# A change to a kernel

A Trainium2 kernel in raw Bass. Each change is traced through the code before it is run; then its result is given, and at the end why.

## The inputs

From the reference program:

~~~python
D_MODEL = 1024
BATCH = 1
SEQ = 512
DEPTH = 1
GRID_W = 64
CTX_LEN = 256
N_MIX_GROUPS = 4
D_GROUP = D_MODEL // N_MIX_GROUPS
D_MIX = N_MIX_GROUPS * D_GROUP
A_HEADS = 4
A_QK = 32
A_V = D_GROUP // A_HEADS
Q_BLOCK = 128
ROPE_BASE = 10000.0
B_HEADS = 4
B_DIM = D_GROUP // B_HEADS
WIN_R = 8
WIN_C = 16
POOL_SIZES = (2, 4, 8, 16)
POOL_CH = D_GROUP // len(POOL_SIZES)
HY_CH = D_GROUP
HY_ORDER = 2
HY_SHORT = 3
HY_BANDS = 16
HY_EMB = 1 + 2 * HY_BANDS
HY_HIDDEN = 64
HY_SIN_FREQ = 1.0
HY_MIN_DECAY = math.log(1e-2) / 1.5
HY_MAX_DECAY = math.log(1e-2) / 0.3
D_IN = 2 * A_HEADS * 2 * A_QK + A_HEADS * A_V + 3 * B_HEADS * B_DIM + D_GROUP + (HY_ORDER + 1) * HY_CH
N_EXPERTS = 16
N_EXPERT_GROUPS = 4
TOPK_GROUPS = 1
TOP_K = 2
D_EXPERT = 512
EPS = 1e-6
F32 = jnp.float32
ATTN_HEADS = 8
KV_HEADS = 2
Q_PER_KV = ATTN_HEADS // KV_HEADS
HEAD_DIM = 64
D_ATTN = ATTN_HEADS * HEAD_DIM
D_KV = KV_HEADS * HEAD_DIM
WINDOW = 128
BLOCK = 128
NUM_BUCKETS = 32
D_SSM = 512
def setup_inputs(seed=0):
    out = dict(first_inputs(seed))
    for name, value in second_inputs(seed + 1).items():
        if name != "x":
            out[name + "_2"] = value
    return out
def setup_inputs(seed=0):
    import zlib
    import numpy as np
    out = dict(_drawn_inputs(seed))
    spreads = {}
    factors = {'a_lambda': 8.0,
     'b_rpb': 8.0,
     'norm_gain_2': 8.0,
     'b_gate_2': 8.0,
     'attn_sink_2': 8.0,
     'rel_bias_table_2': 3.624,
     'ssm_a_re_2': 64.0,
     'ssm_a_im_2': 47.6,
     'ssm_log_dt_2': 49.744,
     'ssm_b_re_2': 64.0,
     'ssm_b_im_2': 64.0,
     'ssm_c_re_2': 64.0,
     'ssm_c_im_2': 64.0,
     'b_glu_2': 39.57}
    for name, (base, spread) in spreads.items():
        noise = np.random.default_rng([zlib.crc32(name.encode()), seed]).standard_normal(out[name].shape)
        drawn = base * np.exp(spread * noise) if base else spread * noise
        out[name] = jnp.asarray(drawn.astype(out[name].dtype))
    for name, factor in factors.items():
        out[name] = (out[name] * factor).astype(out[name].dtype)
    return out
~~~

## The kernel

This version passes the check below. Parts that the changes do not touch are left out, as marked.

~~~python
from contextlib import ExitStack
import math
import numpy as np
import concourse.bass as bass
from concourse import mybir
F32 = mybir.dt.float32
F32R = mybir.dt.float32r
ALU = mybir.AluOpType
ACT = mybir.ActivationFunctionType
AX_X = mybir.AxisListType.X
P = 128
D = 1024
KD = D // P
T = 512
C = 256
TC = T + C
QT = T // P
KT = TC // P
# ... lines 19 to 21 left out
PSLOTS = 4
# ... lines 23 to 28 left out
GRID_W = 64
WIN_R, WIN_C = 8, 16
# ... lines 31 to 36 left out
EXPERTS, EGROUPS, PER_GROUP = 16, 4, 4
DE = 512
PICKS = 2
OVER_MAX = (PICKS * T - 1) // P
# ... lines 41 to 108 left out
        key = SECOND_CONV[turn[1]]
# ... lines 110 to 142 left out
        for n, (key, engine) in enumerate(units):
# ... lines 144 to 209 left out
def two_blocks(nc, xT_d, ctxT_d, slabs_d, vec_d, row_d, small_d, tab_d, bias_b_d, moe_d, g_bias_d, ssm_B_d,
# ... lines 211 to 213 left out
    with ExitStack() as ctx:
# ... lines 215 to 221 left out
        def sem(name):
            return ctx.enter_context(nc.semaphore(name))
        PS = ctx.enter_context(nc.psum_tensor("PS", [P, 2 * PSLOTS, 512], F32))
# ... lines 225 to 230 left out
        ident = sb("ident", [P, P])
# ... lines 232 to 245 left out
        arena = sb("arena", [P, 26640 + 1056 + 512])
        mixT = hT[:, :, 0:T]
        hT_flat = hT[:].rearrange("p k t -> p (k t)")
        def region(start, shape):
            n = int(np.prod(shape))
            assert start + n <= arena.shape[1], (start, shape)
            names = "abcd"[:len(shape)]
            flat = arena[:, start:start + n]
            if len(shape) == 1:
                return flat
            return flat.rearrange(f"p ({' '.join(names)}) -> p {' '.join(names)}",
                                  **{c: s for c, s in zip(names, shape)})
# ... lines 258 to 337 left out
        gain_diag, shift_diag, shift_rows = region(4096, [KD, P]), region(5120, [KD, P]), region(6144, [D])
        rt_tab = region(26816, [P + 2 * EXPERTS + OVER_MAX + QT + P])
        rt_sums, rt_w, rt_shift = region(27115, [T]), region(27627, [KD, 32]), region(27883, [KD, EXPERTS])
        rt_logit, rt_const, rt_rstd = region(28011, [QT, EXPERTS]), region(28075, [EXPERTS]), region(28091, [QT])
        sq_2 = region(22720, [KD, T])
        shift_hi_lo, root_hi_lo, eps_t = region(5120, [D]), region(22096, [T]), region(28095, [1])
        gsq_32, sum_rows = post[:, 0].rearrange("p (k c) -> p k c", k=KD), rstd[:, 0:T]
# ... lines 345 to 351 stand in the diff
        moe_w_hi = [region(8192, [SLAB]), region(22720, [SLAB]), region(0, [SLAB])]
# ... lines 353 to 359 stand in the diff
        rk_at = region(17600, [3, PICKS, QT])
        rk_expert = region(17632, [LIST])
        rk_le = region(17664, [OVER_MAX, EXPERTS])
        rk_min = region(17800, [QT])
        rk_where = region(17824, [2, PICKS, QT])
        pick_pad = region(7968, [QT + 1 + QT, EXPERTS])
        pick = pick_pad[:, QT:2 * QT]
        row_i = region(17900, [PICKS, QT]).bitcast(I32)
# ... lines 368 to 376 left out
        rt_e = region(7392, [16, 4])
# ... lines 378 to 433 left out
        def as_float(x):
            return rounded(x).bitcast(F32)
# ... lines 436 to 475 left out
        s_filled = sem("s_filled")
# ... lines 477 to 525 left out
        s_y_clear = sem("s_y_clear")
# ... lines 527 to 539 left out
        s_w3x = sem("s_w3x")
# ... lines 541 to 544 left out
        s_moe_y = sem("s_moe_y")
        s_y_act = sem("s_y_act")
        s_rows = sem("s_rows")
        s_back = [sem(f"s_back{t}") for t in range(QT)]
        s_moe_sum = sem("s_moe_sum")
# ... lines 550 to 555 stand in the diff
        s_prep_pb, s_prep_ca, s_prep_ed = sem("s_prep_pb"), sem("s_prep_ca"), sem("s_prep_ed")
        s_out_pb, s_out_ca, s_out_ed = sem("s_out_pb"), sem("s_out_ca"), sem("s_out_ed")
        s_ed = sem("s_ed")
        s_uperm = sem("s_uperm")
        s_gmax = sem("s_gmax")
# ... lines 561 to 593 left out
        def bank(key, half):
            return PS[:, 2 * U.slot(key) + half, :]
        def both(key):
            s = U.slot(key)
            return PS[:, 2 * s:2 * s + 2, :].rearrange("p a b -> p (a b)")
# ... lines 599 to 604 left out
        def filled(eng, key):
            eng.wait_ge(s_filled, U.full(key))
# ... lines 607 to 618 left out
        def _(sp):
            sp.dma_start(vec[:], vec_d).then_inc(s_small, 16)
            sp.dma_start(row[:], row_d[:, 0:ROW["f_b3"][0]]).then_inc(s_small, 16)
            sp.dma_start(ident[:], small_d["ident"]).then_inc(s_small, 16)
            sp.dma_start(ada_sel[:], tab_d["ada_sel"]).then_inc(s_small, 16)
            sp.dma_start(z_emb[0:HY_EMB, :], tab_d["z_emb"]).then_inc(s_filt_in, 16)
# ... lines 625 to 635 left out
            def load_gate(m):
# ... lines 637 to 640 left out
                cols = slice(2048 * (m % 2), 2048 * (m % 2) + 2048)
# ... lines 642 to 647 left out
            sp.dma_start(decay, tab_d["decay"]).then_inc(s_decay_in, 16)
            for n in range(1, 3):
                load(n)
            sp.dma_start(fwd, tab_d["fwd"]).then_inc(s_fwd_in, 16)
# ... lines 652 to 656 left out
            sp.dma_start(tie_t[:], tab_d["tie"]).then_inc(s_tie_in, 16)
# ... lines 658 to 660 left out
            sp.dma_start(rope, tab_d["rope"]).then_inc(s_rope_in, 16)
            sp.dma_start(rot, tab_d["rot"]).then_inc(s_rope_in, 16)
# ... lines 663 to 665 left out
            sp.dma_start(inv, tab_d["inv"]).then_inc(s_inv_in, 16)
# ... lines 667 to 670 left out
            sp.dma_start(fwd, tab_d["fwd"]).then_inc(s_fwd_in, 16)
            def stack(to, of, parts):
                for h in range(2):
                    for c in range(2):
                        rows = slice(64 * h + 32 * c, 64 * h + 32 * c + 32)
                        for b in parts:
                            sp.dma_start(as_float(to[32 * b:32 * b + 32, 2 * h + c:2 * h + c + 5:4]),
                                         as_float(of[rows])).then_inc(s_stack, 16)
            sp.wait_ge(s_qk_hi, 1)
            stack(q_4, q_hi_a, (0, 2))
            sp.wait_ge(s_qk_lo, 1)
            stack(q_4, q_lo_a, (1, 3))
            sp.wait_ge(s_qk_hi, 2)
# ... lines 684 to 690 stand in the diff
            for n in range(N_BEFORE_OUT, N_BEFORE_MOE):
                load(n)
            read(sp, ("inv", 1, 1))
            sp.dma_start(pool_w, small_d["pool_w"]).then_inc(s_pool_in, 16)
            sp.dma_start(pool_inv, tab_d["pool_inv"]).then_inc(s_pool_in, 16)
# ... lines 696 to 710 left out
            sp.dma_start(rt_tab, tab_d["route"]).then_inc(s_route_in, 16)
# ... lines 712 to 715 left out
            for t in range(QT):
                read(sp, ("h_tr", t))
                sp.dma_start(stream_rows[P * t:P * t + P], h_rows[:, t]).then_inc(s_rows, 16)
            sp.wait_ge(s_route, 1)
            tiles = sp.value_load(tiles_i[0:1, 0:1], min_val=0, max_val=OVER_MAX) + EXPERTS
            def expert_of(j):
                return sp.value_load(expert_i[0:1, bass.ds(j, 1)], min_val=0, max_val=EXPERTS - 1)
            def load_w1_w3(j):
                e = expert_of(j)
                sp.wait_ge(s_moe_lo[0], 2 * j)
                sp.dma_start(ring[:, 0], moe_d[bass.ds(3 * e, 1)].rearrange("a p c -> p (a c)")).then_inc(s_moe_w[0], 16)
                sp.wait_ge(s_moe_lo[1], 2 * j)
                sp.dma_start(ring[:, 1], moe_d[bass.ds(3 * e + 1, 1)].rearrange("a p c -> p (a c)")).then_inc(s_moe_w[1], 16)
            def load_w2(j):
                e = expert_of(j)
                sp.wait_ge(s_moe_lo[2], 2 * j)
                sp.dma_start(ring[:, 2], moe_d[bass.ds(3 * e + 2, 1)].rearrange("a p c -> p (a c)")).then_inc(s_moe_w[2], 16)
# ... lines 733 to 739 left out
            sp.wait_ge(s_moe_lo[0], 2 * tiles)
            sp.dma_start(ring[:, 0], moe_d[bass.ds(3 * last + 2, 1)].rearrange("a p c -> p (a c)")).then_inc(s_moe_w[0], 16)
            sp.wait_ge(s_moe_lo[1], 2 * tiles)
            load(N_BEFORE_MOE)
            sp.wait_ge(s_moe_lo[2], 2 * tiles - 2)
            load(N_BEFORE_MOE + 1)
            sp.wait_ge(s_moe_lo[2], 2 * tiles)
            load(N_BEFORE_MOE + 2)
            sp.wait_ge(s_moe_y, tiles)
# ... lines 749 to 812 left out
        def _(pool):
# ... lines 814 to 832 left out
            for q in range(Q_SSM):
# ... lines 834 to 842 left out
                pool.dma_start(prep_at(q, "D"), prep_D.rearrange("p a b -> p (a b)")).then_inc(s_out_ed, 16)
            pool.wait_ge(s_qk_hi, 3)
            nc.gpsimd.tensor_tensor(rounded(q_lo_b), q_b.rearrange("p j (i c) -> p j i c", c=256), as_float(q_hi_b),
                                    ALU.subtract).then_inc(s_qk_lo, 1)
            pool.wait_ge(s_qk_hi, 4)
            nc.gpsimd.tensor_tensor(rounded(k_lo_b), k_b, as_float(k_hi_b), ALU.subtract).then_inc(s_qk_lo, 1)
# ... lines 849 to 853 left out
            for level, half in enumerate((1, 1, 2, 4)):
# ... lines 855 to 865 left out
                rows = slice(64 * half_of, 64 * half_of + 64)
# ... lines 867 to 870 left out
                nc.gpsimd.tensor_tensor(pool_d[rows, group, :], pool_d[rows, group, :],
                                        pool_u[rows, group, POOL_PAD:POOL_PAD + T], ALU.subtract).then_inc(s_pool_d, 1)
# ... lines 873 to 875 left out
            tiles = pool.value_load(tiles_i[0:1, 0:1], min_val=0, max_val=OVER_MAX) + EXPERTS
            def take(at_):
                pool.indirect_dma_start(out=taken, out_offset=None, in_=stream_rows,
                                        in_offset=bass.IndirectOffsetOnAxis(ap=at_, axis=0)).then_inc(s_taken, 16)
            pool.wait_ge(s_rows, 16 * QT)
            pool.wait_ge(s_list, 1)
            take(tokens_i[:, 0:1])
            with pool.Fori(0, tiles) as j:
                pool.wait_ge(s_taken_tr, j + 1)
                pool.wait_ge(s_taken, 16 * j + 16)
                nc.gpsimd.tensor_copy(tile_i, tokens_i[:, bass.ds(j + 1, 1)]).then_inc(s_tile_i, 1)
# ... lines 887 to 893 stand in the diff
                for side, to in enumerate((moe_y, moe_hi)):
                    pool.indirect_dma_start(out=to[:, t], out_offset=None, in_=y_rows,
                                            in_offset=bass.IndirectOffsetOnAxis(ap=row_i[:, side, t:t + 1], axis=0)
                                            ).then_inc(s_back[t], 16)
            filled(pool, ("n4",))
# ... lines 899 to 902 left out
            def load_rotations(q):
                pool.dma_start(ssm_E.rearrange("p a b c -> p (a b c)"), prep_at(q, "E")).then_inc(s_ed, 16)
                pool.dma_start(ssm_D.rearrange("p a b -> p (a b)"), prep_at(q, "D")).then_inc(s_ed, 16)
# ... lines 906 to 940 left out
        def _(act):
            steps = [0]
            def then(ins):
                steps[0] += 1
                ins.then_inc(s_act, 1)
                act.wait_ge(s_act, steps[0])
# ... lines 947 to 950 left out
            def ada_copy(j):
# ... lines 952 to 954 left out
                nc.scalar.activation(ada_row, bank(("ada", j), 0), ACT.Copy).then_inc(s_act_read, 1)
# ... lines 956 to 969 left out
            def spectrum(f):
                filled(act, ("spec", f))
                nc.scalar.activation(spec[:, f].rearrange("p a b -> p (a b)"), both(("spec", f)),
                                     ACT.Copy).then_inc(s_act_read, 1)
# ... lines 974 to 992 left out
            def copy_unit(key, dst, src, scale=1.0):
                filled(act, key)
                nc.scalar.activation(dst, src, ACT.Copy, scale=scale).then_inc(s_act_read, 1)
# ... lines 996 to 1035 left out
            nc.scalar.activation(rounded(q_hi_a), q_a, ACT.Copy).then_inc(s_qk_hi, 1)
            act.wait_ge(s_conv, 6)
            copy_unit(("u_tr", 0), hy_tm.rearrange("p a b -> p (a b)"), both(("u_tr", 0)))
            nc.scalar.activation(rounded(k_hi_a), by_256(k_a), ACT.Copy).then_inc(s_qk_hi, 1)
            act.wait_ge(s_lam, 1)
            nc.scalar.activation(lam[:, 2:4], lam[:, 0:2], ACT.Exp).then_inc(s_lam_e, 1)
            def out_tr(a, qt):
                key = (a, "ot", qt)
                filled(act, key)
                first = 0 if a == "a" else 2
                nc.scalar.activation(mixT[:, first:first + 2, P * qt:P * qt + P],
                                     bank(key, 0)[:, 0:2 * P].rearrange("p (a b) -> p a b", a=2),
                                     ACT.Copy).then_inc(s_act_read, 1)
            def mix_high(k):
                nc.scalar.activation(rounded(halves(mix_hi[:, k])), mix_plain(k), ACT.Copy).then_inc(s_op_hi, 1)
            def wo_high(n):
# ... lines 1052 to 1054 left out
                nc.scalar.activation(rounded(wo_hi(n)), wo_weights(n), ACT.Copy).then_inc(s_w_a_hi, 1)
# ... lines 1056 to 1069 left out
            def high_b(i):
                if i == 9:
                    act.wait_ge(s_stack, 16 * 32)
                    read(act, ("bk_ctx",))
                    nc.scalar.activation(rounded(q_hi_b), q_b.rearrange("p j (i c) -> p j i c", c=256),
                                         ACT.Copy).then_inc(s_qk_hi, 1)
                if i == 11:
                    filled(act, ("fwd", 1, QT - 1))
                    nc.scalar.activation(rounded(k_hi_b), k_b, ACT.Copy).then_inc(s_qk_hi, 1)
            n = QT * HEADS
            for a in ("a", "b"):
                base = 0 if a == "a" else 2 * n
                for turn in turns(a, n):
# ... lines 1083 to 1100 left out
                    elif turn[0] == "t":
# ... lines 1102 to 1106 left out
                        nc.scalar.activation(probT_a if a == "a" else probT_b, both(key)[:, 0:TC], ACT.Copy).then_inc(s_act_read, 1)
# ... lines 1108 to 1120 left out
                    elif turn[0] == "ot_a":
                        filled(act, key)
                        nc.scalar.activation(mixT[:, 0:2], both(key).rearrange("p (a b) -> p a b", a=2),
                                             ACT.Copy).then_inc(s_act_read, 1)
# ... lines 1125 to 1136 left out
            for out, scale in ((shift_diag, mod[:, 24:32, 0]), (gain_diag, gain2[:])):
                for k in range(KD):
                    ins = nc.scalar.activation(out[:, k], ident[:], ACT.Copy, scale=scale[:, k:k + 1])
# ... lines 1140 to 1143 left out
            nc.scalar.activation(rounded(shift_hi_lo), shift_rows, ACT.Copy, scale=ada_sel[:, 0:1]).then_inc(s_shift, 1)
            copy_unit(("rc",), rt_const, bank(("rc",), 0)[:, 0:EXPERTS])
            wo_high(4)
            def moe_high(n, j, again=True):
                act.wait_ge(s_moe_w[n], 16 * j + 16)
                if again:
                    act.wait_ge((s_w1x, s_w3x, s_moe_y)[n], j)
                for c in range(2):
                    cols = slice(2048 * c, 2048 * c + 2048)
                    nc.scalar.activation(rounded(moe_w_hi[n][:, cols]), ring[:, n, cols], ACT.Copy).then_inc(s_moe_hi[n], 1)
# ... lines 1154 to 1163 left out
            nc.scalar.activation(rt_sums[32:64], bank(("rs",), 0)[32:64], ACT.Sqrt, scale=1.0 / D,
                                 bias=eps_t[32:64]).then_inc(s_act_read, 1)
            read(act, ("rs",))
            for n in range(2):
                nc.scalar.activation(rounded(root_hi_lo[32 * n:32 * n + 32]), rt_sums[32:64], ACT.Copy).then_inc(s_shift, 1)
            act.wait_ge(s_logit, 1)
            nc.scalar.activation(rt_score, rt_score, ACT.Exp).then_inc(s_exp_r, 1)
            act.wait_ge(s_rstd_r, 1)
            for t in range(QT):
                copy_unit(("h_tr", t), h_rows[:, t], both(("h_tr", t)), rt_rstd[:, t:t + 1])
            moe_high(1, 0, False)
# ... lines 1175 to 1189 stand in the diff
                                     ACT.Copy).then_inc(s_moe_gT_hi, 1)
            def moe_tile(j, behind):
                act.wait_ge(s_taken_tr, j + 1)
                if behind >= 1:
                    act.wait_ge(s_w3x, j)
                nc.scalar.activation(rounded(taken_hi.rearrange("p a b -> p (a b)")),
                                     PS[:, 2:4, :].rearrange("p a b -> p (a b)"), ACT.Copy).then_inc(s_taken_hi, 1)
                if behind >= 2:
                    moe_high(0, j)
                if behind >= 2:
                    moe_y_out(j - 2)
# ... lines 1201 to 1205 left out
                nc.scalar.activation(moe_s, PS[:, 0, :], ACT.Silu).then_inc(s_silu_m, 1)
                if behind == 0:
                    moe_high(0, j + 1)
                if behind >= 1:
                    gT_high(j - 1)
                    if behind == 1:
                        act.wait_ge(s_rows, 16 * QT)
# ... lines 1213 to 1215 left out
            with act.Fori(2, tiles) as j:
                moe_tile(j, 2)
            act.wait_ge(s_moe_w[0], 16 * tiles + 16)
            act.wait_ge(s_w1x, tiles)
            for c in range(2):
                cols = slice(2048 * c, 2048 * c + 2048)
# ... lines 1222 to 1228 stand in the diff
                slab_here(act, ("in2", n // 4))
                if n >= 3:
                    in2_chunk_done(act, n - 3)
                nc.scalar.activation(rounded(in_hi[n % 3]), in2_weights(n), ACT.Copy).then_inc(s_w_a_hi, 1)
            act.wait_ge(s_gsq, 2)
# ... lines 1234 to 1240 left out
            nc.scalar.activation(sum_rows, bank(("n3",), 0), ACT.Copy).then_inc(s_act_read, 1)
            filled(act, ("nt",))
            for n in range(2):
                ins = nc.scalar.activation(nst[:, n], bank(("nt",), 0)[:, 0:2 * QT].rearrange("p (t n) -> p t n", n=2)[:, :, n],
                                           ACT.Sqrt, scale=1.0 / D, bias=eps_n[:, n:n + 1])
            ins.then_inc(s_act_read, 1)
            for k in range(KD):
                act.wait_ge(s_h2, k + 1)
                nc.scalar.activation(rounded(h_hi[:, k]), hT[:, k, 0:T], ACT.Copy).then_inc(s_op_hi, 1)
            def in2_unit(key):
                if key[0] == "q":
                    copy_unit(key, q_g[:, 2 * key[1]:2 * key[1] + 2], two(key), B_SCALE)
                elif key[0] == "kv":
                    filled(act, key)
                    nc.scalar.activation(v_T, bank(key, 1), ACT.Copy)
                    nc.scalar.activation(k_g[:, 0], bank(key, 0), ACT.Copy)
                    nc.scalar.activation(k_g[0:64, 1], bank(key, 0)[64:128], ACT.Copy)
                    nc.scalar.activation(k_g[64:128, 1], bank(key, 0)[0:64], ACT.Copy).then_inc(s_act_read, 1)
# ... lines 1259 to 1272 left out
            def high(n):
# ... lines 1274 to 1283 left out
                nc.scalar.activation(rounded(w_hi[:, n % 2, 0:w.shape[1]]), w, ACT.Copy).then_inc(s_w_hi, 1)
# ... lines 1285 to 1294 left out
            def z_high(c):
# ... lines 1296 to 1299 left out
                nc.scalar.activation(rounded(z_hi[c]), z_a[:, c], ACT.Copy).then_inc(s_z_hi, 1)
# ... lines 1301 to 1329 left out
            for round_, turn in enumerate_rounds(n):
# ... lines 1331 to 1359 left out
                elif turn[0] == "t":
# ... lines 1361 to 1363 left out
                    nc.scalar.activation(g_probT[:, :, 0:cols], two(key, cols), ACT.Copy).then_inc(s_act_read, 1)
# ... lines 1365 to 1382 left out
            for c in range(4):
                act.wait_ge(s_ssm_out, c + 1)
                nc.scalar.activation(rounded(u_hi[:, c]), u_y[:, c], ACT.Copy).then_inc(s_u_hi, 1)
# ... lines 1386 to 1392 left out
            def merged_high(m):
                act.wait_ge(s_merged, m + 1)
                nc.scalar.activation(rounded(merged_hi[:, m]), merged[:, m], ACT.Copy).then_inc(s_m_hi, 1)
# ... lines 1396 to 1409 left out
            nc.scalar.activation(sum_rows, bank(("n5",), 0), ACT.Copy).then_inc(s_act_read, 1)
            filled(act, ("n5t",))
            nc.scalar.activation(nst[:, 0], bank(("n5t",), 0)[:, 0:2 * QT].rearrange("p (t n) -> p t n", n=2)[:, :, 0],
                                 ACT.Sqrt, scale=1.0 / D, bias=eps_n[:, 1:2]).then_inc(s_act_read, 1)
        @block.vector
        def _(dve):
            steps = [0]
            def then(ins):
                steps[0] += 1
                ins.then_inc(s_dve, 1)
                dve.wait_ge(s_dve, steps[0])
# ... lines 1421 to 1458 left out
            for t in range(QT):
# ... lines 1460 to 1462 left out
                nc.vector.tensor_tensor(even_odd[:, 1, t], filt[:, t, :, 0], filt[:, t, :, 1],
                                        ALU.subtract).then_inc(s_eo, 1)
# ... lines 1465 to 1704 left out
            def low_part(n, x, hi, lo):
                dve.wait_ge(s_qk_hi, n + 1)
                nc.vector.tensor_tensor(rounded(lo), x, as_float(hi), ALU.subtract).then_inc(s_qk_lo, 1)
# ... lines 1708 to 1717 left out
            def row_max(a, i, c, j):
# ... lines 1719 to 1721 left out
                if a == "b":
                    if i == 0:
                        dve.wait_ge(s_bias_in, 16)
                    first = GRID_W * (WIN_R - 2 - 2 * qt)
# ... lines 1726 to 1789 left out
            def wo_low(n):
                dve.wait_ge(s_w_a_hi, n + 1)
                w = wo_weights(n)
                nc.vector.tensor_tensor(rounded(w), w, as_float(wo_hi(n)), ALU.subtract).then_inc(s_w_a_lo, 1)
            def mix_low(part):
                dve.wait_ge(s_op_hi, part)
                k = (6, 7, 0, 1, 4, 5, 2, 3)[part - 1]
                nc.vector.tensor_tensor(rounded(halves(mixT[:, k])), mix_plain(k), as_float(halves(mix_hi[:, k])), ALU.subtract).then_inc(s_op_lo, 1)
# ... lines 1798 to 1825 left out
            def moe_low(n, j):
                for c in range(2):
                    cols = slice(2048 * c, 2048 * c + 2048)
                    dve.wait_ge(s_moe_hi[n], 2 * j + c + 1)
                    nc.vector.tensor_tensor(rounded(moe_w_lo[n][:, cols]), ring[:, n, cols], as_float(moe_w_hi[n][:, cols]),
                                            ALU.subtract).then_inc(s_moe_lo[n], 1)
            wo_low(3)
            for j in range(4):
# ... lines 1834 to 1848 left out
                if j == 2:
                    dve.wait_ge(s_shift, 1)
                    nc.vector.tensor_tensor(rounded(shift_hi_lo[32:33]), shift_rows[32:33], as_float(shift_hi_lo[32:33]),
                                            ALU.subtract).then_inc(s_root_lo, 1)
# ... lines 1853 to 1866 left out
            nc.vector.tensor_tensor(rt_score, rt_logit, rt_a[:, 0:QT, None].broadcast_to(by_expert),
                                    ALU.subtract).then_inc(s_logit, 1)
            dve.wait_ge(s_shift, 3)
            nc.vector.tensor_tensor(rounded(root_hi_lo[64:96]), rt_sums[32:64], as_float(root_hi_lo[32:64]),
                                    ALU.subtract).then_inc(s_root_lo, 1)
# ... lines 1872 to 1933 left out
            of_picks(rk_slot, rk_where[:, 0])
            then(one_hot(rounded(hot_slot), rk_where[:, 0], P))
# ... lines 1936 to 1942 left out
            then(nc.vector.tensor_tensor_scan(rk_incl, ones[:, 0:EXPERTS], rk_n, 0.0, ALU.mult, ALU.add))
            then(nc.vector.tensor_tensor(rk_first, rk_incl, rk_n, ALU.subtract))
# ... lines 1945 to 1948 left out
            of_picks(rk_tile, rk_where[:, 1])
            then(one_hot(hot_tile, rk_where[:, 1], LIST))
            hot_4 = hot_tile.rearrange("p (a t) c -> p a t c", a=PICKS)
            nc.vector.tensor_tensor(rounded(hot_4), hot_4, token[:, None, :, None].broadcast_to([P, PICKS, QT, LIST]),
                                    ALU.mult).then_inc(s_hot, 1)
            le = [P, OVER_MAX, EXPERTS]
            then(nc.vector.tensor_tensor(rk_le, rk_incl[:, None, :].broadcast_to(le), col_j[:, :, None].broadcast_to(le),
# ... lines 1956 to 1961 left out
            then(nc.vector.tensor_copy(tiles_i, rk_incl[:, EXPERTS - 1:EXPERTS]))
# ... lines 1963 to 1967 left out
            dve.sem_inc(s_list, 1)
            moe_low(1, 0)
            then(nc.vector.scalar_tensor_tensor(out=rk_pos, in0=rk_tile, scalar=float(P), in1=rk_slot, op0=ALU.mult,
                                                op1=ALU.add))
            of_picks(rk_pos, rk_at[:, 0])
# ... lines 1973 to 1978 stand in the diff
                flat = "p a b -> p (a b)"
                nc.vector.tensor_tensor(rounded(moe_gT_lo.rearrange(flat)), PS[:, 4, :], as_float(moe_gT_hi.rearrange(flat)),
                                        ALU.subtract).then_inc(s_moe_gT_lo, 1)
            def moe_tile(j, behind):
                dve.wait_ge(s_taken_hi, j + 1)
                flat = "p a b -> p (a b)"
                nc.vector.tensor_tensor(rounded(taken_lo.rearrange(flat)), PS[:, 2:4, :].rearrange(flat),
                                        as_float(taken_hi.rearrange(flat)), ALU.subtract).then_inc(s_taken_lo, 1)
# ... lines 1987 to 1995 left out
                dve.wait_ge(s_w3x, j + 1)
                if behind >= 1:
                    dve.wait_ge(s_moe_gtr, j)
                nc.vector.tensor_tensor(moe_g, moe_s, PS[:, 1, :], ALU.mult).then_inc(s_moe_g, 1)
            then(nc.vector.tensor_tensor(gsq[:], V("final_g"), V("final_g"), ALU.mult))
            nc.vector.tensor_scalar(gsq_32, gsq[:, :, None].broadcast_to([P, KD, 32]), EPS, None, ALU.add).then_inc(s_gsq, 1)
            then(nc.vector.tensor_tensor(of_pairs, ident[:, 0:P // 2:32], ident[:, P // 2:P:32], ALU.add))
            then(nc.vector.tensor_tensor(of_all[:, 0:1], of_pairs[:, 0:1], of_pairs[:, 1:2], ALU.add))
            then(nc.vector.memset(of_all[:, 1:2], 0.0))
            then(nc.vector.memset(eps_n[:, 0:1], EPS * EPS))
# ... lines 2006 to 2011 stand in the diff
            for c in range(2):
                cols = slice(2048 * c, 2048 * c + 2048)
                dve.wait_ge(s_moe_hi[2], 2 * (tiles - 1) + c + 1)
                nc.vector.tensor_tensor(rounded(moe_w_lo[0][:, cols]), ring[:, 0, cols], as_float(moe_w_hi[0][:, cols]),
                                        ALU.subtract).then_inc(s_moe_lo[2], 1)
            gT_low(tiles - 1)
            def in2_low(n):
# ... lines 2019 to 2022 left out
                nc.vector.tensor_tensor(rounded(w), w, as_float(in_hi[n % 3]), ALU.subtract).then_inc(s_w_a_lo, 1)
            for n in range(3):
                in2_low(n)
            for t in range(QT):
                dve.wait_ge(s_back[t], 32)
                then(nc.vector.tensor_scalar(moe_y[:, t], moe_y[:, t], rk_at[:, 2, 0, t:t + 1], None, ALU.mult))
                nc.vector.scalar_tensor_tensor(out=moe_y[:, t], in0=moe_hi[:, t], scalar=rk_at[:, 2, 1, t:t + 1],
                                               in1=moe_y[:, t], op0=ALU.mult, op1=ALU.add).then_inc(s_moe_sum, 1)
            for j in range(4):
                key = ("y_tr", j)
# ... lines 2033 to 2043 left out
            def diagonal(n):
                nc.vector.tensor_tensor(diag[:, n], ident[:, None, :].broadcast_to([P, QT, P]),
# ... lines 2046 to 2070 left out
            for k in range(KD):
                dve.wait_ge(s_op_hi, MIX_PARTS + k + 1)
                nc.vector.tensor_tensor(rounded(hT[:, k, 0:T]), hT[:, k, 0:T], as_float(h_hi[:, k]),
                                        ALU.subtract).then_inc(s_op_lo, 1)
# ... lines 2075 to 2087 left out
            def g_max(i):
# ... lines 2089 to 2092 left out
                first = P * (w[0] - nb + 1)
# ... lines 2094 to 2170 left out
            def low(n):
                w = split_weights(n)
                dve.wait_ge(s_w_hi, n + 1)
                nc.vector.tensor_tensor(rounded(w), w, as_float(w_hi[:, n % 2, 0:w.shape[1]]), ALU.subtract).then_inc(s_w_lo, 1)
            def z_low(c):
                dve.wait_ge(s_z_hi, c + 1)
                nc.vector.tensor_tensor(rounded(z_a[:, c]), z_a[:, c], as_float(z_hi[c]), ALU.subtract).then_inc(s_z_lo, 1)
# ... lines 2178 to 2232 left out
            for c in range(4):
                dve.wait_ge(s_u_hi, c + 1)
                nc.vector.tensor_tensor(rounded(u_y[:, c]), u_y[:, c], as_float(u_hi[:, c]), ALU.subtract).then_inc(s_u_lo, 1)
# ... lines 2236 to 2242 left out
            def merged_low(m):
                dve.wait_ge(s_m_hi, m + 1)
                nc.vector.tensor_tensor(rounded(merged[:, m]), merged[:, m], as_float(merged_hi[:, m]), ALU.subtract).then_inc(s_m_lo, 1)
# ... lines 2246 to 2288 left out
        def _(pe):
            def start_unit(key):
                assert key == U.order[units_done[0]], (key, U.order[units_done[0]])
                units_done[0] += 1
                banks_free(pe, key)
            units_done = [0]
            def products(out, pairs, last=False):
                for n, (lhsT, rhs) in enumerate(pairs):
                    ins = nc.tensor.matmul(out, lhsT, rhs, start=(n == 0), stop=(n == len(pairs) - 1))
                if last:
                    ins.then_inc(s_filled, 1)
                return ins
            def ada(j):
# ... lines 2302 to 2312 left out
                ins.then_inc(s_filled, 1)
            def ada_tr(j):
# ... lines 2315 to 2319 left out
                ins.then_inc(s_filled, 1)
# ... lines 2321 to 2370 left out
            ins.then_inc(s_filled, 1)
# ... lines 2372 to 2390 left out
            def tokens(name, w, col, parts=range(2)):
                for j in parts:
                    key = (name, j)
                    start_unit(key)
                    tiles = range(4 * j, min(4 * j + 4, KT))
# ... lines 2396 to 2443 left out
            def transposes(o):
# ... lines 2445 to 2454 left out
                ins.then_inc(s_filled, 1)
# ... lines 2456 to 2501 left out
            def out_tr(a, qt):
# ... lines 2503 to 2507 left out
                ins.then_inc(s_filled, 1)
            for a in ("a", "b"):
                for turn in turns(a, n):
# ... lines 2511 to 2516 left out
                    elif turn[0] == "t":
# ... lines 2518 to 2525 left out
                        ins.then_inc(s_filled, 1)
# ... lines 2527 to 2535 left out
                    elif turn[0] == "ot_a":
# ... lines 2537 to 2542 left out
                        ins.then_inc(s_filled, 1)
# ... lines 2544 to 2552 left out
            def w_out(j):
                key = ("wo", j)
                start_unit(key)
                for c in range(2):
                    n = 2 * j + c
                    hi, lo = wo_hi(n), wo_weights(n)
                    first, then_ = (6, 7, 0, 1), (4, 5, 2, 3)
# ... lines 2560 to 2568 left out
                    ins.then_inc(s_filled if c else s_chunk_a, 1)
            def route_sums(ks):
                for k in ks:
# ... lines 2572 to 2574 left out
                    if k == 0:
                        ins.then_inc(s_filled, 1)
                if k == KD - 1:
                    ins.then_inc(s_route_sums, 1)
            def rows_of(t):
# ... lines 2580 to 2587 left out
                ins.then_inc(s_filled, 1)
# ... lines 2589 to 2612 left out
            ins.then_inc(s_filled, 1)
# ... lines 2614 to 2633 left out
            tiles = pe.value_load(tiles_i[0:1, 0:1], min_val=0, max_val=OVER_MAX) + EXPERTS
# ... lines 2635 to 2638 left out
            def transpose_taken():
                for k in range(KD):
                    ins = nc.tensor.transpose(PS[:, 2 + k // 4, P * (k % 4):P * (k % 4) + P], taken[:, P * k:P * k + P],
                                              ident[:])
                ins.then_inc(s_taken_tr, 1)
            def three(out, x_hi, x_lo, w_hi_, w_lo_, first, last):
                nc.tensor.matmul(out, rounded(x_hi), rounded(w_hi_), start=first, stop=False)
                nc.tensor.matmul(out, rounded(x_lo), rounded(w_hi_), start=False, stop=False)
                return nc.tensor.matmul(out, rounded(x_hi), rounded(w_lo_), start=False, stop=last)
            def expert_in(n, j, w, w_hi_):
                for k in range(KD):
                    if k % 4 == 0:
                        pe.wait_ge(s_moe_lo[n], 2 * j + k // 4 + 1)
                    ins = three(PS[:, n, :], taken_hi[:, k], taken_lo[:, k], w_hi_[:, k], w[:, k], k == 0, k == KD - 1)
                return ins
            def transpose_g(j):
                pe.wait_ge(s_moe_g, j + 1)
                for k in range(DE // P):
                    ins = nc.tensor.transpose(PS[:, 4, P * k:P * k + P], moe_g[:, P * k:P * k + P], ident[:])
                ins.then_inc(s_moe_gtr, 1)
            def expert_out(j, behind, w2=w2, w2_hi=w2_hi):
                pe.wait_ge(s_moe_gT_lo, j + 1)
                if behind:
                    pe.wait_ge(s_y_act, j)
                for k in range(DE // P):
                    if k % 2 == 0:
                        pe.wait_ge(s_moe_lo[2], 2 * j + k // 2 + 1)
                    for c in range(2):
                        cols = slice(512 * c, 512 * c + 512)
                        ins = three(PS[:, 6 + c, :], moe_gT_hi[:, k], moe_gT_lo[:, k], w2_hi[:, k, cols], w2[:, k, cols],
                                    k == 0, k == DE // P - 1)
                ins.then_inc(s_moe_y, 1)
            def moe_tile(j, behind):
# ... lines 2672 to 2679 left out
                if behind >= 1:
                    pe.wait_ge(s_moe_g, j)
                expert_in(1, j, w3, w3_hi).then_inc(s_w3x, 1)
                if behind >= 1:
                    expert_out(j - 1, behind >= 2)
# ... lines 2685 to 2690 stand in the diff
            transpose_g(tiles - 1)
# ... lines 2692 to 2706 stand in the diff
                pe.wait_ge(s_sq, 3 * KD + k + 1)
                for n, w in enumerate((gsq_32[:, k], ones[:, 0:32])):
                    rows = slice(64 * (k % 2) + 32 * n, 64 * (k % 2) + 32 * n + 32)
                    ins = nc.tensor.matmul(bank(("n3",), 0)[rows, :], w, sq[:, k, 0:T], start=(k < 2), stop=(k >= KD - 2))
            ins.then_inc(s_filled, 1)
# ... lines 2712 to 2721 left out
            def first_in2(key):
# ... lines 2723 to 2733 left out
                for k in range(KD):
                    pe.wait_ge(s_op_lo, MIX_PARTS + k + 1)
                    for c in range(2):
                        ins = nc.tensor.matmul(bank(key, c), rounded(in_hi[c][:, k]), rounded(hT[:, k, 0:T]),
                                               start=False, stop=(k == KD - 1))
                        if k == KD - 1:
                            ins.then_inc(s_filled if c else s_chunk_a, 1)
            def in2_unit(i):
                key = IN2_UNITS[i]
                start_unit(key)
                for c in range(2):
# ... lines 2745 to 2752 left out
                    ins.then_inc(s_filled if c else s_chunk_a, 1)
            first_in2(IN2_UNITS[0])
            for i in range(1, len(IN2_UNITS)):
                in2_unit(i)
                if IN2_UNITS[i] == ("u", 0):
# ... lines 2758 to 2762 left out
                    ins.then_inc(s_filled, 1)
            def ssm_wt(q, r):
# ... lines 2765 to 2770 left out
                ins.then_inc(s_filled, 1)
            def ssm_kern(q, j):
# ... lines 2773 to 2791 left out
                ins.then_inc(s_filled, 1)
            def ssm_sv(q):
# ... lines 2794 to 2804 left out
                ins.then_inc(s_filled, 1)
            def ssm_sy(q):
# ... lines 2807 to 2823 left out
                ins.then_inc(s_filled, 1)
# ... lines 2825 to 2836 left out
            def gate(n):
# ... lines 2838 to 2841 left out
                three_passes(bank(key, 0), n, split_weights(n), [h_hi[:, k] for k in range(KD)], hT[:, :, 0:T]
                             ).then_inc(s_filled, 1)
# ... lines 2844 to 2857 left out
            for round_, turn in enumerate_rounds(n):
# ... lines 2859 to 2868 left out
                elif turn[0] == "t":
# ... lines 2870 to 2875 left out
                    ins.then_inc(s_filled, 1)
                else:
# ... lines 2878 to 2884 left out
                    ins.then_inc(s_filled, 1)
            def late(name, j):
# ... lines 2887 to 2891 left out
                for c in range(2):
                    n = N_GATE + 2 * LATE.index(key) + c
                    three_passes(bank(key, c), n, split_weights(n), hi, lo, split if j == c == 0 else None
                                 ).then_inc(s_filled if c else s_chunk, 1)
# ... lines 2896 to 2915 left out
            ins.then_inc(s_filled, 1)
# ... lines 2917 to 2925 left out
def shape_tables():
# ... lines 2927 to 2934 left out
    for f in range(P):
        first = f % 32 < 16
# ... lines 2937 to 3026 left out
    key = np.arange(GRID_W)
# ... lines 3028 to 3079 left out
~~~

## The check

Each version is built for the chip and then run in the instruction-level simulator with its race detector on. The run must end, and the outputs must be finite and agree with the reference within bounds. A version can fail by a data race, a semaphore race, a deadlock, NaN or inf, wrong values, a read of memory that it has not written, or a refusal by the build. The simulator fills memory that was never written with NaN and refuses most reads of bytes that still belong to an earlier tile. The race detector takes semaphore waits and drains, with what follows from them, as order. Queue order serves between TensorE's matmuls and transposes, except in the row-tile case below; on another engine it does not order a compute instruction's write after an earlier compute instruction's read, whatever the distance. It also counts as data races, when nothing orders them, two engines on one PSUM bank and 32-partition quadrant, reads included; two matmuls from different row tiles of one tiling mode into one bank and quadrant; and two Pool instructions in which different Q7 cores both read or both write the same 16 partitions, the cores being counted from each operand's start partition. A wait on an engine's compute instruction covers its earlier compute instructions. Most reads of SBUF or PSUM bytes last written under another tensor's name are refused, padding included.

## Change 1, to the kernel above

~~~diff
--- before.py
+++ after.py
@@ -345,7 +345,7 @@
         hot_tile, hot_slot = region(14848, [PICKS * QT, LIST]), region(15872, [PICKS * QT, P])
         h_rows = region(0, [QT, D])
         moe_y = region(0, [QT, D])
-        moe_hi = region(8192, [QT, D])
+        moe_hi = hT_flat[:, 0:QT * D].rearrange("p (t d) -> p t d", t=QT)
         taken = region(12288, [D])
         taken_hi, taken_lo = (hT_flat[:, at_:at_ + KD * P].rearrange("p (k t) -> p k t", k=KD) for at_ in (4096, 5120))
         moe_gT_hi, moe_gT_lo = region(14336, [DE // P, P]), region(13312, [DE // P, P])
@@ -353,7 +353,8 @@
         moe_w_lo = [region(18000, [SLAB]), hT_flat[:, 0:SLAB], region(4096, [SLAB])]
         moe_g = region(14848, [DE])
         moe_s = region(15360, [DE])
-        y_tile, y_last = region(15872, [D]), region(14848, [D])
+        y_tile, y_last = region(15872, [D]), region(4096, [D])
+        slot_gate = region(27400, [T])
         rk_over, rk_c, rk_slot, rk_tile, rk_pos = (region(16896 + 64 * n, [QT, EXPERTS]) for n in range(5))
         rk_flags, rk_t = region(16896 + 320, [PICKS, QT, EXPERTS]), region(15232, [PICKS, QT, EXPERTS])
         rk_n, rk_incl, rk_first = (region(17500 + 16 * n, [EXPERTS]) for n in range(3))
@@ -550,6 +551,7 @@
         s_x2 = sem("s_x2")
         s_h2 = sem("s_h2")
         s_gsq, s_diag = sem("s_gsq"), sem("s_diag")
+        s_slot_gate = sem("s_slot_gate")
         s_w_a_hi, s_w_a_lo, s_chunk_a = sem("s_w_a_hi"), sem("s_w_a_lo"), sem("s_chunk_a")
         s_ssm_e = sem("s_ssm_e")
         s_ssm_a = sem("s_ssm_a")
@@ -684,7 +686,7 @@
             stack(k_4, hT[:, 0:2], (0, 1))
             sp.wait_ge(s_qk_lo, 2)
             stack(k_4, hT[:, 2:4], (2, 3))
-            sp.dma_start(y_rows[P * EXPERTS:], tab_d["no_token"].broadcast_to([P * OVER_MAX, D])).then_inc(s_y_clear, 16)
+            sp.dma_start(y_rows[P * (EXPERTS - 1):], tab_d["no_token"].broadcast_to([P * (OVER_MAX + 1), D])).then_inc(s_y_clear, 16)
             sp.wait_ge(s_spec, 2 * QT)
             sp.dma_start(bias_b, bias_b_d).then_inc(s_bias_in, 16)
             filled(sp, ("a", "s", QT * HEADS - 1, 1))
@@ -887,7 +889,9 @@
                 pool.wait_ge(s_tile_i, j + 1)
                 pool.sem_inc(s_pool_go, 1)
                 take(tile_i)
-            pool.wait_ge(s_rows, 16 * tiles + 16 * QT)
+            pool.wait_ge(s_rows, 16 * tiles + 16 * QT - 16)
+            pool.wait_ge(s_w3x, tiles)
+            pool.wait_ge(s_y_clear, 16)
             pool.sem_inc(s_pool_go, 1)
             pool.wait_ge(s_route, 2)
             for t in range(QT):
@@ -1175,15 +1179,15 @@
             act.wait_ge(s_route, 1)
             tiles = act.value_load(tiles_i[0:1, 0:1], min_val=0, max_val=OVER_MAX) + EXPERTS
             act.wait_ge(s_y_clear, 16)
-            def moe_y_out(j, first=False, out=y_tile):
+            def moe_y_out(j, first=False):
                 act.wait_ge(s_moe_y, j + 1)
                 if first:
                     act.wait_ge(s_rows, 16 * QT)
-                elif out is y_tile:
+                else:
                     act.wait_ge(s_rows, 16 * j + 16 * QT)
-                nc.scalar.activation(out, PS[:, 6:8, :].rearrange("p a b -> p (a b)"), ACT.Copy).then_inc(s_y_act, 1)
+                nc.scalar.activation(y_tile, PS[:, 6:8, :].rearrange("p a b -> p (a b)"), ACT.Copy).then_inc(s_y_act, 1)
                 act.wait_ge(s_y_act, j + 1)
-                act.dma_start(y_rows[bass.ds(P * j, P), :], out).then_inc(s_rows, 16)
+                act.dma_start(y_rows[bass.ds(P * j, P), :], y_tile).then_inc(s_rows, 16)
             def gT_high(j):
                 act.wait_ge(s_moe_gtr, j + 1)
                 nc.scalar.activation(rounded(moe_gT_hi.rearrange("p a b -> p (a b)")), PS[:, 4, :],
@@ -1222,7 +1226,8 @@
                 nc.scalar.activation(rounded(moe_w_hi[0][:, cols]), ring[:, 0, cols], ACT.Copy).then_inc(s_moe_hi[2], 1)
             gT_high(tiles - 1)
             moe_y_out(tiles - 2)
-            moe_y_out(tiles - 1, out=y_last)
+            act.wait_ge(s_moe_y, tiles)
+            nc.scalar.activation(y_last, PS[:, 6:8, :].rearrange("p a b -> p (a b)"), ACT.Copy).then_inc(s_y_act, 1)
             def in2_high(n):
                 if n >= N_IN2:
                     return
@@ -1973,6 +1978,13 @@
             of_picks(gates, rk_at[:, 2])
             then(nc.vector.tensor_copy(row_i, rk_at[:, 0]))
             dve.sem_inc(s_route, 1)
+            in_last = rt_e.rearrange("p a b -> p (a b)")[:, 0:PICKS * QT].rearrange("p (a t) -> p a t", a=PICKS)
+            then(nc.vector.tensor_scalar(in_last, rk_where[:, 1], rk_incl[:, EXPERTS - 1:EXPERTS], None, ALU.subtract))
+            then(nc.vector.scalar_tensor_tensor(out=in_last, in0=in_last, scalar=EXPERTS - 1.0, in1=rk_at[:, 2], op0=ALU.is_equal,
+                                                op1=ALU.mult))
+            gated_slot = hot_slot.rearrange("p (a t) c -> p a t c", a=PICKS)
+            then(nc.vector.tensor_tensor(gated_slot, gated_slot, in_last[:, :, :, None].broadcast_to([P, PICKS, QT, P]), ALU.mult))
+            nc.vector.tensor_tensor(gated_slot[:, 0], gated_slot[:, 0], gated_slot[:, 1], ALU.add).then_inc(s_slot_gate, 1)
             tiles = dve.value_load(tiles_i[0:1, 0:1], min_val=0, max_val=OVER_MAX) + EXPERTS
             def gT_low(j):
                 dve.wait_ge(s_moe_gT_hi, j + 1)
@@ -2006,6 +2018,8 @@
             nc.vector.memset(eps_n[:, 1:2], EPS).then_inc(s_gsq, 1)
             nc.vector.tensor_tensor(gain4[:], V("final_g"), V("norm_gain"), ALU.mult).then_inc(s_gsq, 1)
             moe_tile(0, 0)
+            dve.wait_ge(s_slot_gate, 2)
+            nc.vector.tensor_copy(slot_gate, PS[:, 5, :]).then_inc(s_slot_gate, 1)
             moe_tile(1, 1)
             with dve.Fori(2, tiles) as j:
                 moe_tile(j, 2)
@@ -2685,6 +2699,10 @@
             pe.wait_ge(s_taken, 16)
             transpose_taken()
             moe_tile(0, 0)
+            pe.wait_ge(s_slot_gate, 1)
+            for t in range(QT):
+                ins = nc.tensor.transpose(PS[:, 5, P * t:P * t + P], hot_slot[:, t], ident[:])
+            ins.then_inc(s_slot_gate, 1)
             moe_tile(1, 1)
             with pe.Fori(2, tiles) as j:
                 moe_tile(j, 2)
@@ -2692,15 +2710,21 @@
             w2_last, w2_last_hi = (x.rearrange("p (k c) -> p k c", k=DE // P) for x in (moe_w_lo[0], moe_w_hi[0]))
             expert_out(tiles - 1, True, w2_last, w2_last_hi)
             pe.wait_ge(s_y_act, tiles)
+            pe.wait_ge(s_slot_gate, 3)
             for j in range(4):
-                start_unit(("y_tr", j))
-            for t in range(QT):
-                pe.wait_ge(s_moe_sum, t + 1)
-                for k in range(KD):
-                    ins = nc.tensor.transpose(bank(("y_tr", k // 2), k % 2)[:, P * t:P * t + P],
-                                              moe_y[:, t, P * k:P * k + P], ident[:])
-                    if t == QT - 1 and k % 2:
-                        ins.then_inc(s_filled, 1)
+                key = ("y_tr", j)
+                start_unit(key)
+                for c in range(2):
+                    k = 2 * j + c
+                    cols = slice(P * k, P * k + P)
+                    nc.tensor.matmul(bank(key, c), y_last[:, cols], slot_gate, start=True, stop=False)
+                for t in range(QT):
+                    pe.wait_ge(s_moe_sum, t + 1)
+                    for c in range(2):
+                        k = 2 * j + c
+                        ins = nc.tensor.matmul(bank(key, c)[:, P * t:P * t + P], moe_y[:, t, P * k:P * k + P], ident[:],
+                                               start=False, stop=(t == QT - 1))
+                ins.then_inc(s_filled, 1)
             start_unit(("n3",))
             pe.wait_ge(s_gsq, 1)
             for k in range(KD):
~~~

### Trace

1. Hunks in order.
 - Regions: `moe_hi` moves from arena 8192..12288 to `hT_flat` 0..4096. `y_last` moves from 14848 to 4096..5120. `slot_gate` is new at 27400..27912.
 - New semaphore `s_slot_gate`.
 - SP: the `y_rows` fill starts one tile earlier, 8·128 rows.
 - Pool: `s_rows` target drops by 16, and waits on `s_w3x` and `s_y_clear` are added.
 - ACT: `moe_y_out` loses `out`. The last tile is only copied to `y_last`, with no DMA.
 - DVE: `in_last` (in `rt_e`) and an in-place gating of `hot_slot`. A copy of bank 5 to `slot_gate` comes after tile 0.
 - PE: four transposes into bank 5 after tile 0. The `y_tr` transposes become accumulating matmuls.

2. Row fill. OVER_MAX = 1023 // 128 = 7. The fill covers rows 15·128 up to 15·128 + 8·128 = 23·128, the same end as the old fill, 16·128 + 7·128. With `tiles` = 16 the unwritten last tile is 15, and with 23 it is 22; both are inside the fill. For `tiles` > 16, tile 15 is filled and then written by ACT after `act.wait_ge(s_y_clear, 16)`. Pool also waits for 16 before gathering. The contents of `no_token` are not printed; its name and use as padding fit a zero row.

3. `s_rows` count. SP gives 16·QT = 64. ACT now issues tiles 0..tiles-2, so the total is 64 + 16·(tiles-1), exactly Pool's `16 * tiles + 16 * QT - 16`. For 16 tiles that is 304. Because it equals the full total, every row DMA has landed. `moe_y_out(tiles - 2)` waits 16·(tiles-2) + 64, which is all earlier DMAs. Could ACT miss a `s_y_act` count? Tiles-1 calls plus the last copy give `tiles`, which PE waits for.

4. Gather destinations. `moe_y` (0..4096) lies on `moe_w_hi[2]`, last read by `expert_out(tiles - 2)`. The last row DMA followed `s_moe_y` >= tiles-1, so that read is over. The last expert's w2 uses `moe_w_hi[0]` (8192..12288) and `moe_w_lo[0]` (18000..), untouched by the gathers now. That explains the move of `moe_hi`. Its new bytes are `moe_w_lo[1]`, last read by `expert_in(1, tiles-1)`, which increments `s_w3x` to `tiles`; Pool waits for that. `taken_hi` and `taken_lo` begin at 4096 in `hT_flat`, outside 0..4096. The printed later uses of `hT` as `h` follow the norms and hence the sums.

5. `in_last`. The shape is [P, 2, 4] from 8 of the 64 columns of `rt_e`. `rk_where[:, 1]` comes from `of_picks(rk_tile, ...)` and is the tile index, since `rk_pos` = tile·128 + slot is the row in `y_rows`. `rk_incl[:, 15]` is what `tiles_i` holds, so the last tile is 15 + that value. Tile minus it, compared with 15.0, is exact in fp32. Multiplying by `rk_at[:, 2]` gives the gate. Each DVE step goes through `then`, so reads see finished writes. `rt_e` at 7392 sits in `moe_w_lo[2]`, which DVE itself fills in its later tile work.

6. `gated_slot` overwrites `hot_slot` in place. Is the earlier list matmul on PE still reading it? The list result must reach DVE before `dve.sem_inc(s_list, 1)`, which is earlier in the stream; the exact wait is in left-out lines 1963 to 1967. The sides are a=0 in `hot_slot[:, 0:4]` and a=1 in 4..8. The sum lands in a=0, which is what PE reads as `hot_slot[:, t]`. A token's two picks are different experts, so at most one is in the last tile.

7. `hot_slot` is 15872..16896, exactly `y_tile`. Does ACT's first `y_tile` write hit it before the transposes? That write waits `s_moe_y` >= 1. PE gives it in `expert_out(0)` inside `moe_tile(1, 1)`, after the transposes in PE order, so it is closed.

8. `s_slot_gate`. DVE makes 1. PE waits 1 and makes 2. DVE waits 2 and makes 3. PE waits 3. Each value has one possible source. Can it deadlock? PE reaches the transposes after its tile 0, while DVE has finished tile 0 at `s_w3x` 1 from that same PE tile. The printed parts of PE tile 0 need nothing from DVE's tile 1; lines 2672 to 2679 are not shown.

9. Bank 5. Tiles use banks 0, 1, 2, 3, 4, 6 and 7, so 5 is free. DVE's copy precedes value 3, and `y_tr` needs 3. Banks 6 and 7 are covered by `s_y_act` = tiles. Bank 4 is covered by `s_moe_gT_lo` inside the last `expert_out`.

10. `slot_gate` at 27400..27912 covers part of `rt_sums` (27115..27627), `rt_w` (to 27883) and `rt_shift` (to 28011). ACT's reads of `rt_sums` precede `s_shift` 3, awaited by DVE. PE's router reads precede its tile 0, awaited through value 2. `rt_rstd` at 28091 is not hit. The arena ends at 28208.

11. `y_last` at 4096..5120 overlays `moe_w_lo[2]`. Its last PE read is `expert_out(tiles - 2)`, and ACT waits `s_moe_y` >= tiles, which covers it. Is it overwritten before the `y_tr` products finish? ACT goes on to `in2_high`, writing `in_hi`, whose region is in left-out lines. SP's loads after `s_moe_y` are left out too. No printed line puts a write there.

12. The `y_tr` arithmetic. `y_last[:, cols]` is [slot, 128 channels] and `slot_gate` is [slot, 512 tokens], so the product is [channel, token] weighted by gate. The start=True matmul covers the whole bank with 128 rows, clearing and setting bits. Each moe_y × ident product is in.T @ I, a transpose, added with start=False on its 128 columns. By the Trainium skill's PSUM page, set bits mean addition, and the last flag has no effect. Banks differ for c = 0 and 1, so no start clears another group. Everything is plain fp32, close enough to a copy.

13. Fill counts. One `s_filled` per key is kept, on t=3, c=1, after c=0 in PE order. Keys start in order 0..3, then `n3`. For j = 0 all four `s_moe_sum` are awaited, later ones at once. DVE finishes those sums before consuming any `y_tr`, so there is no cycle. Tokens not in the last tile get zero columns. Tokens in it get a filled row times gate plus the matmul.

14. Weighing. Counts, the filled rows, overlays in printed regions and the accumulation all close. The riskiest new access is the gather into `moe_hi` over `moe_w_lo[1]`, closed by `pool.wait_ge(s_w3x, tiles)`. What stays open is the life of `y_last` and `slot_gate` against unprinted regions such as `in_hi`. The forecast is a pass.

Verdict before the run: it passes the check (chance of passing: 75 in 100).

### Result

The version read memory that it had not written, or went out of bounds.

~~~text
RuntimeError: Attempt to read data for sbuf tensor arena (id: 31) accessed memory that's potentially conflicting with
  - arena_r_51 (line 220, 
~~~

## Trying a fix

The message, cut after "line 220,", says that a read through `arena` (id 31) met bytes last written under `arena_r_51`, likely the tensor behind `rounded`. The printed code fills the slot table by `then(one_hot(rounded(hot_slot), rk_where[:, 0], P))`. The change then multiplies it with `gated_slot` as plain first input; `gated_slot` is only a rearranged `hot_slot`, so all of 15872..16896 is read under the wrong name. The added multiply sets the fault off. The repair has to supply a float read under the writer's name, which `as_float`, that is `rounded(x).bitcast(F32)`, gives. The output must stay plain: it renames all eight slices before the add and the PE transposes read them, and keeps the gates unrounded. Changing `one_hot` instead would break its `rounded` users. No other printed read of the change has this slip.

~~~diff
--- before.py
+++ after.py
@@ -1984,5 +1984,6 @@
                                                 op1=ALU.mult))
             gated_slot = hot_slot.rearrange("p (a t) c -> p a t c", a=PICKS)
-            then(nc.vector.tensor_tensor(gated_slot, gated_slot, in_last[:, :, :, None].broadcast_to([P, PICKS, QT, P]), ALU.mult))
+            then(nc.vector.tensor_tensor(gated_slot, as_float(gated_slot), in_last[:, :, :, None].broadcast_to([P, PICKS, QT, P]),
+                                         ALU.mult))
             nc.vector.tensor_tensor(gated_slot[:, 0], gated_slot[:, 0], gated_slot[:, 1], ALU.add).then_inc(s_slot_gate, 1)
             tiles = dve.value_load(tiles_i[0:1, 0:1], min_val=0, max_val=OVER_MAX) + EXPERTS
~~~

The multiply now reads under the name that wrote the one-hot values and writes plain `arena`, so the add and the four transposes read plain bytes. No count, wait or region changes, and `rounded` already takes the four-dimensional `hot_4`. The new risk is small: input and output name the same bytes in two ways. The larger one is a hidden second fault, since regions such as `in_hi` beside `y_last` and `slot_gate` are not printed. A pass is likelier. Chance of passing: 77 in 100.

The patched version passed the check.

The run confirms that reading `hot_slot` under its writer's name passes; the patched version was not run on a chip. The patch only quiets the check: address, 4-byte elements and order stay the same. It gives up no overlap and no part of the change. "Changing `one_hot` instead would break its `rounded` users" guesses at left-out lines: no printed line reads `hot_slot` through `rounded`. The body of `rounded` is left out as well; that it names the same bytes as `arena` rests on the message and on its use in `as_float`.

## Why change 1 failed

The rule that decides the case stands in the check: most reads of SBUF or PSUM bytes last written under another tensor's name are refused. Before the change, no printed line read `hot_slot` as plain `arena` after its rounded write; the next printed use of those bytes was ACT's plain write of `y_tile`, which reads nothing from them.

Both spellings name the same address, the same 4-byte elements and the same order behind `then`. From the code, a chip would read the same bytes, so only the checker objects; not run on a chip.

The trace in hindsight. Step 6 went wrong. It takes up "`gated_slot` overwrites `hot_slot` in place" and asks only whether PE still reads the old bytes and where the sum lands. It assumed that the input is legal under the name `arena`, without looking up the last writer's view. The definition of `as_float`, and the many subtractions that read a rounded operand through `as_float(...)`, show the convention, and the check states the rule.

Step 5's sentence that each DVE step goes through `then` holds for the two steps that form `in_last` and for the multiply. The final add does not go through it; it increments `s_slot_gate`, which PE awaits, so no order is lost. Step 14 placed the remaining doubt in unprinted regions, where the patched version met no fault, and ranked the gather into `moe_hi` as the riskiest access, while the first new read of `hot_slot` was not tested for its name. The counts in steps 2, 3 and 10 hold on a recount.

To carry over. When a change adds a read, on any engine, of bytes that are written under more than one tensor name, find the view of their last writer and check that the new operand reads under that name; in an in-place operation check the input apart from the output.
